# A change to a kernel

A Trainium2 kernel in Tile. Each change is traced through the code before it is run; then its result is given, and at the end why.

## The inputs

From the reference program:

~~~python
D_MODEL = 1024
BATCH = 1
SEQ = 512
DEPTH = 1
EPS = 1e-6
HG_HEADS = 4
HG_DK = 128
HG_DV = 128
HG_CHUNK = 64
HG_W = HG_HEADS * HG_DK
HG_VW = HG_HEADS * HG_DV
ATT_HEADS = 8
ATT_DH = 64
ATT_W = ATT_HEADS * ATT_DH
IDX_HEADS = 4
IDX_DH = 64
TOPK_MAX = 256
Q_BLOCK = 128
REL_BUCKETS = 32
REL_MAX_DIST = 128
PEER_HEADS = 8
PEER_NKEYS = 128
PEER_EXPERTS = PEER_NKEYS * PEER_NKEYS
PEER_QDIM = 256
PEER_HALF = PEER_QDIM // 2
PEER_TOPK = 16
PEER_TOKEN_BLOCK = 128
IN_SIZES = (HG_W, HG_W, HG_VW, HG_VW, ATT_W, ATT_DH, ATT_DH, IDX_HEADS * IDX_DH, IDX_DH, IDX_HEADS, D_MODEL, D_MODEL)
IN_WIDTH = sum(IN_SIZES)
kernel_name = "hybrid_hgrn2_dsa_peer_block"
_drawn_inputs = setup_inputs
def setup_inputs(seed: int = 0) -> dict:
    key = jax.random.key(seed)
    ks = jax.random.split(key, 20)
    f32 = jnp.float32
    nrm = lambda k, shape, scale: jax.random.normal(k, shape, f32) * scale
    return {
        "x": nrm(ks[0], (BATCH, SEQ, D_MODEL), 1.0),
        "norm_mix": 1.0 + nrm(ks[1], (DEPTH, D_MODEL), 0.02),
        "w_in": nrm(ks[2], (DEPTH, D_MODEL, IN_WIDTH), D_MODEL ** -0.5),
        "hg_lb": nrm(ks[3], (DEPTH + 1, HG_W), 0.1),
        "hg_norm": 1.0 + nrm(ks[4], (DEPTH, HG_HEADS, HG_DV), 0.02),
        "idx_k_norm_g": 1.0 + nrm(ks[5], (DEPTH, IDX_DH), 0.02),
        "idx_k_norm_b": nrm(ks[6], (DEPTH, IDX_DH), 0.01),
        "rel_bias": nrm(ks[7], (REL_BUCKETS, ATT_HEADS), 0.1),
        "w_up_a": nrm(ks[8], (DEPTH, HG_VW, D_MODEL), HG_VW ** -0.5),
        "w_up_b": nrm(ks[9], (DEPTH, ATT_W, D_MODEL), ATT_W ** -0.5),
        "w_out": nrm(ks[10], (DEPTH, D_MODEL, D_MODEL), D_MODEL ** -0.5),
        "norm_ffn": 1.0 + nrm(ks[11], (DEPTH, D_MODEL), 0.02),
        "peer_wq": nrm(ks[12], (DEPTH, D_MODEL, PEER_HEADS * PEER_QDIM), D_MODEL ** -0.5),
        "peer_keys": nrm(ks[13], (DEPTH, 2, PEER_HEADS, PEER_NKEYS, PEER_HALF), PEER_HALF ** -0.5),
        "peer_u": nrm(ks[14], (DEPTH, PEER_EXPERTS, D_MODEL), D_MODEL ** -0.5),
        "peer_v": nrm(ks[15], (DEPTH, PEER_EXPERTS, D_MODEL), PEER_HEADS ** -0.5),
        "norm_final": 1.0 + nrm(ks[16], (D_MODEL,), 0.02),
    }
def setup_inputs(seed=0):
    import zlib
    import numpy as np
    out = dict(_drawn_inputs(seed))
    spreads = {}
    factors = {'hg_lb': 5.051,
     'hg_norm': 10.28,
     'idx_k_norm_g': 173.44,
     'idx_k_norm_b': 200.0,
     'rel_bias': 17.319,
     'norm_final': 23.432,
     'norm_ffn': 9.371}
    for name, (base, spread) in spreads.items():
        noise = np.random.default_rng([zlib.crc32(name.encode()), seed]).standard_normal(out[name].shape)
        drawn = base * np.exp(spread * noise) if base else spread * noise
        out[name] = __import__('jax').numpy.asarray(drawn.astype(out[name].dtype))
    for name, factor in factors.items():
        out[name] = (out[name] * factor).astype(out[name].dtype)
    return out
~~~

## The kernel

This version passes the check below.

~~~python
import math
from contextlib import ExitStack
import numpy as np
import concourse.bass as bass
import concourse.tile as tile
from concourse import mybir
from concourse._compat import with_exitstack
F32 = mybir.dt.float32
F32R = mybir.dt.float32r
F16 = mybir.dt.float16
BF16 = mybir.dt.bfloat16
I32 = mybir.dt.int32
U32 = mybir.dt.uint32
U8 = mybir.dt.uint8
AF = mybir.ActivationFunctionType
OP = mybir.AluOpType
AX = mybir.AxisListType
PSUM = bass.MemoryType.PSUM
DRAM = bass.MemoryType.DRAM
S = 512
D = 1024
NB = 4
P = 128
EPS = 1e-6
NEG = -1.0e30
TAKEN = -3.0e38
HQ, HF, HI, HOG, AQ, AK, AV, IQ, IK, IW, GA, GB = (
    0, 512, 1024, 1536, 2048, 2560, 2624, 2688, 2944, 3008, 3012, 4036)
@with_exitstack
def trunk(ctx, tc, A, out, dbg=None):
    nc = tc.nc
    dve, act, pool, pe, sync = nc.vector, nc.scalar, nc.gpsimd, nc.tensor, nc.sync
    def dump(name, t):
        if dbg is not None and name in dbg:
            sync.dma_start(dbg[name], t)
    consts = ctx.enter_context(tc.tile_pool(name="consts", bufs=1))
    dram = ctx.enter_context(tc.tile_pool(name="dram", bufs=1, space=DRAM))
    def const(name, shape, dt, src, q=None):
        t = consts.tile(shape, dt, name=name)
        (q or act).dma_start(t, src)
        return t
    def bcast_row(name, src, n):
        t = consts.tile([P, n], F32, name=name)
        act.dma_start(t, bass.AP(tensor=src.tensor, offset=src.offset, ap=[[0, P], [1, n]]))
        return t
    half = consts.tile([P, 16], F32, name="half")
    pool.memset(half, -0.5)
    def rstd(pl, ss, n, k):
        ms = pl.tile([P, k], F32, name="rs_ms")
        dve.tensor_scalar(ms, ss, 1.0 / n, EPS, op0=OP.mult, op1=OP.add)
        r = pl.tile([P, k], F32, name="rs_r")
        pool.tensor_tensor(r, ms, half[:, :k], op=OP.pow)
        return r
    def mm3(ps, lhs, rhs, first, last, **kw):
        (lh, ll), (rh, rl) = lhs, rhs
        pe.matmul(ps, lh, rh, start=first, stop=False, **kw)
        pe.matmul(ps, lh, rl, start=False, stop=False, **kw)
        pe.matmul(ps, ll, rh, start=False, stop=last, **kw)
    wst = ctx.enter_context(tc.tile_pool(name="wst", reuse_waits="tile", bufs=2))
    bigs = ExitStack()
    big = bigs.enter_context(tc.tile_pool(name="big", reuse_waits="tile", bufs=1))
    yaT = big.tile([P, 4, S], F32, name="yaT")
    ybT = big.tile([P, 4, S], F32, name="ybT")
    late = ctx.enter_context(tc.tile_pool(name="late", reuse_waits="tile", side="right", bufs=1))
    gate_d = dram.tile([16, P, S], F32, name="gate_d")
    bias_d = dram.tile([P, 8, 640], F32, name="bias_d")
    pas = ExitStack()
    pa = pas.enter_context(tc.tile_pool(name="pa", reuse_waits="tile", bufs=1))
    wk = pas.enter_context(tc.tile_pool(name="wk", reuse_waits="tile", bufs=2))
    pxs = ExitStack()
    px = pxs.enter_context(tc.tile_pool(name="px", reuse_waits="tile", bufs=1))
    eks = ExitStack()
    ek = eks.enter_context(tc.tile_pool(name="ek", reuse_waits="tile", bufs=2))
    pps = ExitStack()
    pp = pps.enter_context(tc.tile_pool(name="pp", reuse_waits="tile", bufs=2, space=PSUM))
    def psum(shape, tag, bufs=2):
        return pp.tile(shape, F32, name="ps_" + tag, bufs=bufs)
    def weight(src, n=1024, q=None):
        raw = wst.tile([P, 1056], F32, name="w_raw", bufs=3)
        (q or sync).dma_start(raw[:, :n], src)
        hi = wst.tile([P, 1056], F32R, name="w_hi")
        act.copy(hi[:, :n], raw[:, :n])
        lo = wst.tile([P, 1056], F32R, name="w_lo")
        pace[0] = dve.tensor_tensor(lo[:, :n], raw[:, :n], hi[:, :n].bitcast(F32), op=OP.subtract)
        return hi[:, :n], lo[:, :n]
    pace = [None]
    def cut(w, c):
        return [z.rearrange("p (c m) -> p c m", c=c) for z in w]
    ident = const("ident", [P, P], F32, A["ident"], act)
    gmix = pa.tile([P, 8], F32, name="gmix")
    act.dma_start(gmix, A["gmix"])
    ones = pa.tile([P, P], F32, name="ones")
    pool.memset(ones, 1.0)
    xnH = px.tile([P, 8, S], F32R, name="xnH")
    xnL = px.tile([P, 8, S], F32R, name="xnL")
    xts = []
    for c in range(8):
        xt = ek.tile([P, S], F32, name="xt", bufs=8)
        sync.dma_start(xt, A["xT"][c])
        xts.append(xt)
        if c == 1:
            w_misc = weight(A["w_misc"], 1056)
    sqp = psum([P, S], "tr")
    for c in range(8):
        xt = xts[c]
        act.activation(xnH[:, c, :], xt, AF.Copy, scale=gmix[:, c:c + 1])
        dve.scalar_tensor_tensor(xnL[:, c, :], xt, gmix[:, c:c + 1], xnH[:, c, :].bitcast(F32), op0=OP.mult,
                                 op1=OP.subtract)
        sq = ek.tile([P, S], F32, name="sq", bufs=3)
        if c % 2:
            pool.tensor_tensor(sq, xt, xt, op=OP.mult)
        else:
            act.activation(sq, xt, AF.Square)
        pe.matmul(sqp, ones, sq, start=(c == 0), stop=(c == 7))
    sqs = ek.tile([P, NB, P], F32, name="sqs", bufs=1)
    act.copy(sqs, sqp.rearrange("p (b t) -> p b t", b=NB))
    ps = psum([P, NB, P], "tr")
    for b in range(NB):
        pe.transpose(ps[:, b, :], sqs[:, b, :], ident)
    rn = pa.tile([P, NB], F32, name="rn")
    dve.tensor_scalar(rn, ps[:, :, 0], 1.0 / D, EPS, op0=OP.mult, op1=OP.add)
    pool.tensor_tensor(rn, rn, half[:, :NB], op=OP.pow)
    rb = px.tile([P, S], F32, name="rb")
    ps = psum([P, NB, P], "tr")
    for b in range(NB):
        pe.matmul(ps[:, b, :], rn[:, b:b + 1].to_broadcast([P, P]), ident, start=True, stop=True)
    act.copy(rb, ps.rearrange("p b t -> p (b t)"))
    hgm = pa.tile([P, 8, P], U8, name="hgm")
    hgf = ek.tile([P, 8, P], F32, name="hgf", bufs=1)
    act.dma_start(hgf, A["hgmask"])
    pool.tensor_copy(hgm, hgf)
    gn = px.tile([P, 512], F32, name="gn")
    act.dma_start(gn, bass.AP(tensor=A["hg_norm"].tensor, offset=A["hg_norm"].offset, ap=[[0, P], [1, 512]]))
    ikgb = pa.tile([P, 2, 64], F32, name="ikgb")
    act.dma_start(ikgb[:, 0, :], bass.AP(tensor=A["ikg"].tensor, offset=A["ikg"].offset, ap=[[0, P], [1, 64]]))
    act.dma_start(ikgb[:, 1, :], bass.AP(tensor=A["ikb"].tensor, offset=A["ikb"].offset, ap=[[0, P], [1, 64]]))
    cmask = pa.tile([P, P], F32, name="cmask")
    act.dma_start(cmask, A["cmask"])
    lbr = pa.tile([P, 2, 4], F32, name="lbr")
    act.dma_start(lbr, A["hg_lb"])
    lbm = pa.tile([P, 4], F32, name="lbm")
    dve.tensor_tensor(lbm, lbr[:, 0, :], lbr[:, 1, :], op=OP.max)
    dve.tensor_tensor(lbr, lbr, lbm[:, None, :].to_broadcast([P, 2, 4]), op=OP.subtract)
    act.activation(lbr, lbr, AF.Exp)
    dve.tensor_tensor(lbm, lbr[:, 0, :], lbr[:, 1, :], op=OP.add)
    dve.reciprocal(lbm, lbm)
    lb = pa.tile([P, 4], F32, name="lb")
    dve.tensor_tensor(lb, lbr[:, 0, :], lbm, op=OP.mult)
    oml = pa.tile([P, 4], F32, name="oml")
    dve.tensor_scalar(oml, lb, -1.0, 1.0, op0=OP.mult, op1=OP.add)
    buck = ek.tile([32, 640], F32, name="buck", bufs=1)
    act.dma_start(buck, A["buck"])
    relb = ek.tile([32, 8], F32, name="relb", bufs=1)
    act.dma_start(relb, A["rel_bias"])
    brow = px.tile([8, 640], F32, name="brow")
    for u0, u1 in ((0, 512), (512, 640)):
        ps = psum([P, 512], "tr")
        pe.matmul(ps[:8, :u1 - u0], relb, buck[:, u0:u1], start=True, stop=True)
        act.copy(brow[:, u0:u1], ps[:8, :u1 - u0])
    dve.memset(brow[:, 512:640], NEG)
    eks.close()
    hks = ExitStack()
    hk = hks.enter_context(tc.tile_pool(name="hk", reuse_waits="tile", bufs=2))
    def proj_T(off, evac, t0=0):
        hi, lo = cut(weight(A["wT_%d" % off]), 8)
        ps = psum([P, S], "mm")
        for c in range(8):
            mm3(ps[:, :S - t0], (hi[:, c, :], lo[:, c, :]), (xnH[:, c, t0:], xnL[:, c, t0:]), c == 0, c == 7)
        evac(ps[:, :S - t0])
    def proj_N(name, evac):
        for g in range(2):
            pss = [psum([P, 2, 256], "mm") for _ in range(2)]
            for k in range(2):
                hi, lo = cut(weight(A["%s_%d_%d" % (name, g, k)]), 4)
                for b in range(NB):
                    bs = slice(b * P, (b + 1) * P)
                    for c in range(4):
                        cc = k * 4 + c
                        mm3(pss[b // 2][:, b % 2, :], (xnH[:, cc, bs], xnL[:, cc, bs]), (hi[:, c, :], lo[:, c, :]),
                            cc == 0 and b % 2 == 0, cc == 7 and b % 2 == 1, skip_group_check=True)
            for q in range(2):
                evac(g, q, pss[q])
    misc = pa.tile([P, NB, 132], F32, name="misc")
    hi, lo = cut(w_misc, 8)
    for b in range(NB):
        ps = psum([P, S], "mm")
        for c in range(8):
            bs = slice(b * P, (b + 1) * P)
            mm3(ps[:, :132], (xnH[:, c, bs], xnL[:, c, bs]), (hi[:, c, :], lo[:, c, :]), c == 0, c == 7)
        act.activation(misc[:, b, :], ps[:, :132], AF.Copy, scale=rn[:, b:b + 1])
    av = misc[:, :, 0:64]
    iw = pa.tile([P, NB, 4], F32, name="iw")
    dve.tensor_scalar(iw, misc[:, :, 128:132], 0.5, None, op0=OP.mult)
    ikc = wk.tile([P, NB, 64], F32, name="t2k", bufs=4)
    iks = hk.tile([P, NB], F32, name="iks", bufs=1)
    ikq = wk.tile([P, NB, 64], F32, name="t2k", bufs=4)
    dve.tensor_reduce(iks, misc[:, :, 64:128], axis=AX.X, op=OP.add)
    dve.tensor_scalar(iks, iks, 1.0 / 64, None, op0=OP.mult)
    dve.tensor_tensor(ikc, misc[:, :, 64:128], iks[:, :, None].to_broadcast([P, NB, 64]), op=OP.subtract)
    dve.tensor_tensor(ikq, ikc, ikc, op=OP.mult)
    iks2 = hk.tile([P, NB], F32, name="iks2", bufs=1)
    dve.tensor_reduce(iks2, ikq, axis=AX.X, op=OP.add)
    ikr = rstd(wk, iks2, 64, NB)
    ikn = wk.tile([P, NB, 2, 64], F32, name="t2k", bufs=4)
    dve.tensor_tensor(ikc, ikc, ikr[:, :, None].to_broadcast([P, NB, 64]), op=OP.mult)
    dve.tensor_tensor(ikc, ikc, ikgb[:, 0:1, :].to_broadcast([P, NB, 64]), op=OP.mult)
    for j in range(2):
        dve.tensor_tensor(ikn[:, :, j, :], ikc, ikgb[:, 1:2, :].to_broadcast([P, NB, 64]), op=OP.add)
    ikT = pa.tile([P, S], F32, name="ikT")
    ps = psum([P, S], "tr")
    for b in range(NB):
        pe.transpose(ps[:, b * P:(b + 1) * P], ikn[:, b].rearrange("p a e -> p (a e)"), ident)
    act.copy(ikT, ps)
    iqT = pa.tile([P, 2, 384], F32, name="iqT")
    for j in range(2):
        proj_T(IQ + j * P, lambda ps, j=j: dve.tensor_tensor(iqT[:, j, :], ps, rb[:, P:], op=OP.mult), t0=P)
    selm = {}
    def select(b):
        n = (b + 1) * P
        sc = wk.tile([P, S], F32, name="isc")[:, :n]
        for j in range(4):
            o = (j % 2) * 64
            ps = psum([P, S], "at", 1)
            pe.matmul(ps[:, :n], iqT[o:o + 64, j // 2, (b - 1) * P:b * P], ikT[o:o + 64, :n], start=True, stop=True)
            rl = wk.tile([P, S], F32, name="t2k", bufs=4)
            act.activation(rl[:, :n], ps[:, :n], AF.Relu, scale=0.125)
            if j == 0:
                dve.tensor_scalar(sc, rl[:, :n], iw[:, b, 0:1], 0.0, op0=OP.mult, op1=OP.add)
            else:
                dve.scalar_tensor_tensor(sc, rl[:, :n], iw[:, b, j:j + 1], sc, op0=OP.mult, op1=OP.add)
        dve.tensor_tensor(sc[:, n - P:], sc[:, n - P:], cmask, op=OP.add)
        for i in range(16):
            mx = wk.tile([P, 8], F32, name="mx")
            dve.max(mx, sc)
            dve.match_replace(sc, mx, sc, TAKEN)
        selm[b] = pa.tile([P, n], BF16, name="selm%d" % b)
        dve.tensor_scalar(selm[b], sc, -2.0e38, NEG, op0=OP.is_gt, op1=OP.mult)
    identb = pa.tile([P, P], BF16, name="identb")
    dve.tensor_copy(identb, ident)
    vv = hk.tile([P, NB, 512], F32, name="vv", bufs=1)
    gs = hk.tile([P, NB, 512], F32, name="gs", bufs=1)
    OFF = {(0, 1): 0, (2, 3): 1, (0, 2): 2, (0, 3): 3, (1, 2): 4, (1, 3): 5}
    def hg_proj(h):
        qt = hk.tile([P, S], F32, name="hq")
        ft = hk.tile([P, S], F32, name="hf")
        kt = hk.tile([P, S], F32, name="hkt")
        qp = hk.tile([P, S], F32, name="hqp")
        def evq(ps):
            sg = wk.tile([P, S], F32, name="t2k", bufs=4)
            dve.tensor_tensor(qt, ps, rb, op=OP.mult)
            act.activation(sg, qt, AF.Sigmoid)
            dve.tensor_tensor(qt, qt, sg, op=OP.mult)
        def evf(ps):
            dve.tensor_tensor(ft, ps, rb, op=OP.mult)
            act.activation(ft, ft, AF.Sigmoid)
            dve.tensor_scalar(ft, ft, oml[:, h:h + 1], lb[:, h:h + 1], op0=OP.mult, op1=OP.add)
            dve.tensor_scalar(kt, ft, -1.0, 1.0, op0=OP.mult, op1=OP.add)
        proj_T(HQ + h * P, evq)
        proj_T(HF + h * P, evf)
        dve.tensor_tensor(qp, qt, ft, op=OP.mult)
        return qt, ft, kt, qp
    def step(kt, qp, tt, T, c, toff):
        n = S // (2 * c)
        Tv = T[:, toff:toff + 2 * n].rearrange("p (n two) -> p n two", two=2)
        kv = kt.rearrange("p (n two c) -> p n two c", two=2, c=c)
        qv = qp.rearrange("p (n two c) -> p n two c", two=2, c=c)
        dve.tensor_tensor(kv[:, :, 0, :], kv[:, :, 0, :], Tv[:, :, 1:2].to_broadcast([P, n, c]), op=OP.mult)
        dve.tensor_tensor(qv[:, :, 1, :], qv[:, :, 1, :], Tv[:, :, 0:1].to_broadcast([P, n, c]), op=OP.mult)
        noff = 0 if c == 1 else toff + 2 * n
        if n > 1:
            dve.tensor_tensor(tt[:, noff:noff + n], Tv[:, :, 0], Tv[:, :, 1], op=OP.mult)
        return tt, noff
    def hg_chain(h, tiles):
        qt, ft, kt, qp = tiles
        tt = hk.tile([P, S], F32, name="htt")
        acc = hk.tile([P, NB, P], F32, name="hacc")
        pool.memset(acc, 0.0)
        ao = hk.tile([P, 6, P], F32, name="hao", bufs=1)
        T, toff = ft, 0
        for l in range(8):
            q = qt if l == 0 else qp
            ps = psum([P, NB, P], "hg")
            for b in range(NB):
                bs = slice(b * P, (b + 1) * P)
                pe.matmul(ps[:, b, :], kt[:, bs], q[:, bs], start=True, stop=True)
            dve.copy_predicated(acc, hgm[:, l:l + 1, :].to_broadcast([P, NB, P]), ps)
            if l > 0:
                T, toff = step(kt, qp, tt, T, 1 << (l - 1), toff)
        ps = psum([P, NB, P], "hg")
        for i, (s, t) in enumerate(((0, 1), (2, 3))):
            pe.matmul(ps[:, i, :], kt[:, s * P:(s + 1) * P], qp[:, t * P:(t + 1) * P], start=True, stop=True)
        act.copy(ao[:, 0:2, :], ps[:, 0:2, :])
        T, toff = step(kt, qp, tt, T, P, toff)
        ps = psum([P, NB, P], "hg")
        for s in range(2):
            pe.matmul(ps[:, 2 * s:2 * s + 2, :], kt[:, s * P:(s + 1) * P], qp[:, 256:], start=True, stop=True)
        act.copy(ao[:, 2:6, :], ps)
        po = psum([P, NB, P], "hg")
        for b in range(NB):
            for s in range(b + 1):
                pe.matmul(po[:, b, :], acc[:, b, :] if s == b else ao[:, OFF[s, b], :],
                          vv[:, s, h * P:(h + 1) * P], start=(s == 0), stop=(s == b))
        o2 = wk.tile([P, NB, P], F32, name="t2k", bufs=4)
        act.activation(o2, po, AF.Square)
        ss = wk.tile([P, NB], F32, name="hss")
        dve.tensor_reduce(ss, o2, axis=AX.X, op=OP.add)
        r = rstd(wk, ss, P, NB)
        dve.tensor_tensor(o2, po, r[:, :, None].to_broadcast([P, NB, P]), op=OP.mult)
        dve.tensor_tensor(o2, o2, gs[:, :, h * P:(h + 1) * P], op=OP.mult)
        ps = psum([P, NB, P], "tr")
        for b in range(NB):
            pe.transpose(ps[:, b, :], o2[:, b, :], ident)
        act.copy(yaT[:, h, :], ps.rearrange("p b t -> p (b t)"))
    def ev_og(g, q, ps):
        sg = wk.tile([P, 2, 256], F32, name="t2k", bufs=4)
        og = wk.tile([P, 2, 256], F32, name="t2k", bufs=4)
        for i in range(2):
            act.activation(og[:, i, :], ps[:, i, :], AF.Copy, scale=rn[:, 2 * q + i:2 * q + i + 1])
        act.activation(sg, og, AF.Sigmoid)
        dve.tensor_tensor(sg, og, sg, op=OP.mult)
        dve.tensor_tensor(gs[:, 2 * q:2 * q + 2, g * 256:g * 256 + 256], sg,
                          gn[:, None, g * 256:g * 256 + 256].to_broadcast([P, 2, 256]), op=OP.mult)
    def gate(m):
        def evg(ps):
            g = wk.tile([P, S], F32, name="t2k", bufs=4)
            dve.tensor_tensor(g, ps, rb, op=OP.mult)
            act.activation(g, g, AF.Sigmoid)
            sync.dma_start(gate_d[m], g)
        proj_T(GA + m * P, evg)
    akT = pa.tile([P, S], F32, name="akT")
    aqT = pa.tile([P, 4, S], F32, name="aqT")
    att = {}
    aks = [None]
    def attend(b, h):
        n = (b + 1) * P
        if h == 0:
            att[b] = psum([P, 8, 64], "yb", 1), wk.tile([P, 8], F32, name="rs")
        py, rs = att[b]
        o = (h % 2) * 64
        bt = aks[0].tile([P, S], F32, name="bt", bufs=3)
        act.dma_start(bt[:, :n], bass.AP(tensor=bias_d.tensor, offset=bias_d.offset + 640 * h + 127 + S - n,
                                         ap=[[8 * 640 - 1, P], [1, n]]))
        ps = psum([P, S], "hg")
        pe.matmul(ps[:, :n], aqT[o:o + 64, h // 2, b * P:(b + 1) * P], akT[o:o + 64, :n], start=True, stop=(b < 1))
        if b >= 1:
            pe.matmul(ps[:, :n], identb, selm[b], start=False, stop=True)
        lg = aks[0].tile([P, S], F32, name="lg", bufs=3)
        mx = wk.tile([P, 1], F32, name="lmx")
        dve.tensor_tensor_reduce(out=lg[:, :n], in0=ps[:, :n], in1=bt[:, :n], scale=1.0, scalar=-3.0e38,
                                 op0=OP.add, op1=OP.max, accum_out=mx)
        dve.tensor_scalar(mx, mx, -1.0, None, op0=OP.mult)
        act.activation(lg[:, :n], lg[:, :n], AF.Exp, bias=mx, accum_out=rs[:, h:h + 1])
        ps = psum([P, NB, P], "tr")
        for s in range(b + 1):
            pe.transpose(ps[:, s, :], lg[:, s * P:(s + 1) * P], ident)
        pt = aks[0].tile([P, NB, P], F32, name="pt", bufs=3)
        act.copy(pt[:, :b + 1, :], ps[:, :b + 1, :])
        for s in range(b + 1):
            pe.matmul(py[:, h, :], pt[:, s, :], av[:, s, :], start=(s == 0), stop=(s == b))
        if h < 7:
            return
        dve.reciprocal(rs, rs)
        yt = wk.tile([P, 8, 64], F32, name="t2k", bufs=4)
        dve.tensor_tensor(yt, py, rs[:, :, None].to_broadcast([P, 8, 64]), op=OP.mult)
        yf = yt.rearrange("p h e -> p (h e)")
        ps = psum([P, NB, P], "tr")
        for c in range(4):
            pe.transpose(ps[:, c, :], yf[:, c * P:(c + 1) * P], ident)
        act.copy(ybT[:, :, b * P:(b + 1) * P], ps)
    select(1)
    def ev_v(g, q, ps):
        for b in (2 * q, 2 * q + 1):
            act.activation(vv[:, b, g * 256:g * 256 + 256], ps[:, b % 2, :], AF.Copy, scale=rn[:, b:b + 1])
    proj_N("w_hi", ev_v)
    h0 = hg_proj(0)
    sync.dma_start(bias_d.rearrange("t h u -> h t u"), brow[:, None, :].to_broadcast([8, P, 640]))
    proj_N("w_hog", ev_og)
    h1 = hg_proj(1)
    hg_chain(0, h0)
    proj_T(AK, lambda ps: dve.tensor_tensor(akT, ps, rb, op=OP.mult))
    for j in range(4):
        proj_T(AQ + j * P, lambda ps, j=j: dve.scalar_tensor_tensor(aqT[:, j, :], ps, 0.125, rb, op0=OP.mult,
                                                                     op1=OP.mult))
    h2 = hg_proj(2)
    hg_chain(1, h1)
    for m in range(0, 2):
        gate(m)
    h3 = hg_proj(3)
    hg_chain(2, h2)
    for m in range(2, 5):
        gate(m)
    hg_chain(3, h3)
    for m in range(5, 8):
        gate(m)
    hks.close()
    akst = ExitStack()
    aks[0] = akst.enter_context(tc.tile_pool(name="ak", reuse_waits="tile", bufs=3))
    select(2)
    for i in range(32):
        if i == 6:
            select(3)
        attend(i // 8, i % 8)
        if i % 4 == 3:
            gate(8 + i // 4)
    akst.close()
    pxs.close()
    pas.close()
    x2 = late.tile([P, NB, D], F32, name="x2")
    gffn = late.tile([P, D], F32, name="gffn")
    gfin = late.tile([P, D], F32, name="gfin")
    for t, n in ((gffn, "norm_ffn"), (gfin, "norm_final")):
        act.dma_start(t, bass.AP(tensor=A[n].tensor, offset=A[n].offset, ap=[[0, P], [1, D]]))
    for b in range(NB):
        act.dma_start(x2[:, b, :], A["x"][b * P:(b + 1) * P, :])
    xf0 = late.tile([P, D], F32, name="xf0")
    eidx = late.tile([P, P], I32, name="eidx")
    gw0 = late.tile([P, P], F32, name="gw0")
    iw12 = late.tile([P, 3, 3, P], F32, name="iw12")
    NT = 3 * P
    xfs = ctx.enter_context(tc.tile_pool(name="xfs", reuse_waits="tile", side="right", bufs=1))
    xfH = xfs.tile([P, 8, S], F32R, name="xfH")
    xfL = xfs.tile([P, 8, S], F32R, name="xfL")
    mps = ExitStack()
    mp = mps.enter_context(tc.tile_pool(name="mp", reuse_waits="tile", side="right", bufs=2))
    yH = mp.tile([P, 8, S], F32R, name="yH", bufs=1)
    yL = mp.tile([P, 8, S], F32R, name="yL", bufs=1)
    hH = mp.tile([P, 8, S], F32R, name="hH", bufs=1)
    hL = mp.tile([P, 8, S], F32R, name="hL", bufs=1)
    for br, y in enumerate((yaT, ybT)):
        for c in range(4):
            k = br * 4 + c
            act.copy(yH[:, k, :], y[:, c, :])
            dve.tensor_tensor(yL[:, k, :], y[:, c, :], yH[:, k, :].bitcast(F32), op=OP.subtract)
    for m in range(8):
        hi, lo = cut(weight(A["w_up"][m]), 8)
        gt = mp.tile([P, 2, S], F32, name="gt")
        act.dma_start(gt, gate_d.rearrange("(two m) p t -> m p two t", two=2)[m])
        for br in range(2):
            ps = psum([P, S], "mm")
            for c in range(4):
                k = br * 4 + c
                mm3(ps, (hi[:, k, :], lo[:, k, :]), (yH[:, k, :], yL[:, k, :]), c == 0, c == 3)
            dve.tensor_tensor(gt[:, br, :], ps, gt[:, br, :], op=OP.mult)
        ht = mp.tile([P, S], F32, name="ht")
        dve.tensor_tensor(ht, gt[:, 0, :], gt[:, 1, :], op=OP.add)
        act.copy(hH[:, m, :], ht)
        dve.tensor_tensor(hL[:, m, :], ht, hH[:, m, :].bitcast(F32), op=OP.subtract)
    for n in range(2):
        wo = [psum([P, 512], "hg") for _ in range(2)] + [psum([P, 512], "mm") for _ in range(2)]
        for k in range(4):
            hi, lo = cut(weight(A["w_out"][n, k]), 2)
            for b in range(NB):
                bs = slice(b * P, (b + 1) * P)
                for c in range(2):
                    cc = k * 2 + c
                    mm3(wo[b], (hH[:, cc, bs], hL[:, cc, bs]), (hi[:, c, :], lo[:, c, :]), cc == 0, cc == 7)
        for b in range(NB):
            xs = x2[:, b, n * 512:(n + 1) * 512]
            dve.tensor_tensor(xs, wo[b], xs, op=OP.add)
    mps.close()
    rks = ExitStack()
    rk = rks.enter_context(tc.tile_pool(name="rk", reuse_waits="tile", side="right", bufs=2))
    iota = rk.tile([P, 17], F32, name="iota", bufs=1)
    act.dma_start(iota, A["iota"][:, :17])
    for b in range(NB):
        xf = xf0 if b == 0 else rk.tile([P, D], F32, name="xf")
        ss = rk.tile([P, 1], F32, name="fss")
        act.activation(xf, x2[:, b, :], AF.Square, accum_out=ss)
        r = rstd(rk, ss, D, 1)
        dve.scalar_tensor_tensor(xf, x2[:, b, :], r, gffn, op0=OP.mult, op1=OP.mult)
        for c4 in range(2):
            ps = psum([P, 4, P], "tr")
            for j in range(4):
                c = c4 * 4 + j
                pe.transpose(ps[:, j, :], xf[:, c * P:(c + 1) * P], ident)
            cs = slice(c4 * 4, c4 * 4 + 4)
            dh = xfH[:, cs, b * P:(b + 1) * P]
            act.copy(dh, ps)
            dve.tensor_tensor(xfL[:, cs, b * P:(b + 1) * P], ps, dh.bitcast(F32), op=OP.subtract)
    def scores(m):
        hi, lo = cut(weight(A["peer_wq"][m]), 8)
        kT = rk.tile([P, P], F32, name="kT")
        act.dma_start(kT, A["keysT"][:, m, :])
        ps = psum([P, S], "mm")
        for c in range(8):
            mm3(ps, (hi[:, c, :], lo[:, c, :]), (xfH[:, c, :], xfL[:, c, :]), c == 0, c == 7)
        qT = rk.tile([P, S], F32, name="qT")
        act.copy(qT, ps)
        ps = psum([P, NB, P], "tr")
        for b in range(NB):
            pe.matmul(ps[:, b, :], qT[:, b * P:(b + 1) * P], kT, start=True, stop=True)
        sc = rk.tile([P, NB, P], F32, name="sc", bufs=6)
        act.copy(sc, ps)
        return sc
    def top16(trip):
        for val, pos, s in trip:
            dve.max(val[:, 0:8], s)
        for val, pos, s in trip:
            dve.max_index(pos[:, 0:8], val[:, 0:8], s)
        for val, pos, s in trip:
            dve.match_replace(s, val[:, 0:8], s, TAKEN)
        for val, pos, s in trip:
            dve.max(val[:, 8:16], s)
        for val, pos, s in trip:
            dve.max_index(pos[:, 8:16], val[:, 8:16], s)
    def picks(h, sc2):
        v1 = rk.tile([P, NB, 2, 16], F32, name="v1")
        ii = rk.tile([P, NB, 2, 16], U32, name="ii")
        for z in range(2):
            top16([(v1[:, b, z, :], ii[:, b, z, :], sc2[z][:, b, :]) for b in range(NB)])
        fi = rk.tile([P, NB, 2, 17], F32, name="fi")
        dve.tensor_copy(fi[:, :, 0, 1:], ii[:, :, 0, :])
        dve.tensor_copy(fi[:, :, 0, 0:1], ii[:, :, 0, 0:1])
        dve.tensor_copy(fi[:, :, 1, :16], ii[:, :, 1, :])
        cand = rk.tile([P, NB, 17, 8], F32, name="cand")
        dve.tensor_tensor(cand[:, :, 0:2, :].rearrange("p i r b -> p i (r b)"), v1[:, :, 1, :],
                          v1[:, :, 0, 0:1].to_broadcast([P, NB, 16]), op=OP.add)
        dve.tensor_tensor(cand[:, :, 2:, :], v1[:, :, 0, 1:, None].to_broadcast([P, NB, 15, 8]),
                          v1[:, :, 1, None, 0:8].to_broadcast([P, NB, 15, 8]), op=OP.add)
        tv = rk.tile([P, NB, 16], F32, name="tv")
        tp = rk.tile([P, NB, 16], U32, name="tp")
        top16([(tv[:, b, :], tp[:, b, :], cand[:, b].rearrange("p r b -> p (r b)")) for b in range(NB)])
        ab = rk.tile([P, 2, NB, 16], U32, name="ab")
        dve.tensor_scalar(ab[:, 0], tp, 3, None, op0=OP.logical_shift_right)
        dve.tensor_scalar(ab[:, 1], tp, 7, None, op0=OP.bitwise_and)
        abf = rk.tile([P, 2, NB, 16], F32, name="abf")
        dve.tensor_copy(abf, ab)
        r1 = rk.tile([P, NB, 16], F32, name="r1")
        dve.tensor_scalar(r1, abf[:, 0], 1.0, 8.0, op0=OP.is_equal, op1=OP.mult)
        dve.tensor_tensor(abf[:, 1], abf[:, 1], r1, op=OP.add)
        e12 = rk.tile([P, 2, NB, 16], F32, name="e12")
        for z in range(2):
            n = 17 - z
            oh = rk.tile([P, NB, 16, 17], F32, name="oh")[:, :, :, :n]
            dve.tensor_tensor(oh, abf[:, z, :, :, None].to_broadcast([P, NB, 16, n]),
                              iota[:, None, None, :n].to_broadcast([P, NB, 16, n]), op=OP.is_equal)
            dve.tensor_tensor(oh, oh, fi[:, :, z, None, :n].to_broadcast([P, NB, 16, n]), op=OP.mult)
            dve.tensor_reduce(e12[:, z], oh, axis=AX.X, op=OP.add)
        nm = rk.tile([P, NB, 16], F32, name="nm")
        dve.tensor_tensor(nm, tv, tv[:, :, 0:1].to_broadcast([P, NB, 16]), op=OP.subtract)
        act.activation(nm, nm, AF.Exp)
        ws = rk.tile([P, NB], F32, name="ws")
        dve.tensor_reduce(ws, nm, axis=AX.X, op=OP.add)
        dve.reciprocal(ws, ws)
        hs = slice(h * 16, (h + 1) * 16)
        dve.scalar_tensor_tensor(eidx[:, hs], e12[:, 0, 0], 128.0, e12[:, 1, 0], op0=OP.mult, op1=OP.add)
        dve.tensor_tensor(gw0[:, hs], nm[:, 0, :], ws[:, 0:1].to_broadcast([P, 16]), op=OP.mult)
        for z in range(2):
            act.copy(iw12[:, :, z, hs], e12[:, z, 1:, :])
        dve.tensor_tensor(iw12[:, :, 2, hs], nm[:, 1:, :], ws[:, 1:, None].to_broadcast([P, 3, 16]), op=OP.mult)
    LEAD = 80
    UPRE = 24
    TG, QJ = 32, 4
    NG = NT // TG
    g_d = dram.tile([NG, P, P, TG], F32, name="g_d")
    h_d = dram.tile([LEAD, P, NT], F32, name="h_d")
    def u_chunk(j, ps):
        hi, lo = cut(weight(A["uT"][j]), 8)
        for c in range(8):
            mm3(ps[:, :NT], (hi[:, c, :], lo[:, c, :]), (xfH[:, c, P:], xfL[:, c, P:]), c == 0, c == 7)
        hgt = wst.tile([P, NT], F32, name="hg", bufs=3)
        act.activation(hgt, ps[:, :NT], AF.Gelu)
        if j < LEAD:
            sync.dma_start(h_d[j], hgt)
        return hgt
    for h in range(8):
        sc2 = [scores(2 * h), scores(2 * h + 1)]
        for j in range(h * UPRE // 8, (h + 1) * UPRE // 8):
            u_chunk(j, psum([P, 512], "hg"))
        picks(h, sc2)
    rks.close()
    bigs.close()
    pps.close()
    up = ctx.enter_context(tc.tile_pool(name="up", reuse_waits="tile", bufs=2, space=PSUM))
    gp = ctx.enter_context(tc.tile_pool(name="gp", reuse_waits="tile", bufs=4))
    wk = ctx.enter_context(tc.tile_pool(name="wk4", reuse_waits="tile", bufs=2))
    hh = wk.tile([P, P], F32, name="hh", bufs=1)
    ah = wk.tile([P, P], F32, name="ah", bufs=1)
    scr = wk.tile([P, D], F32, name="scr", bufs=1)
    def row(tab, k):
        g = gp.tile([P, D], F32, name="row")
        pool.indirect_dma_start(out=g, out_offset=None, in_=A[tab],
                                in_offset=bass.IndirectOffsetOnAxis(ap=eidx[:, k:k + 1], axis=0))
        return g
    def u_row(k):
        dve.tensor_tensor_reduce(out=scr, in0=row("peer_u", k), in1=xf0, scale=1.0, scalar=0.0, op0=OP.mult,
                                 op1=OP.add, accum_out=hh[:, k:k + 1])
        if k == P - 1:
            act.activation(ah, hh, AF.Gelu)
            dve.tensor_tensor(ah, ah, gw0, op=OP.mult)
    def v_row(k):
        if k == 0:
            dve.tensor_scalar(acc, row("peer_v", k), ah[:, k:k + 1], None, op0=OP.mult)
        else:
            dve.scalar_tensor_tensor(acc, row("peer_v", k), ah[:, k:k + 1], acc, op0=OP.mult, op1=OP.add)
    def finish(b, src, wk):
        o = wk.tile([P, D], F32, name="o_fin", bufs=2)
        for n, s in enumerate(src):
            w = D // len(src)
            dve.tensor_tensor(o[:, n * w:(n + 1) * w], s, x2[:, b, n * w:(n + 1) * w], op=OP.add)
        ss = wk.tile([P, 1], F32, name="ss")
        act.activation(scr, o, AF.Square, accum_out=ss)
        r = rstd(wk, ss, D, 1)
        dve.scalar_tensor_tensor(o, o, r, gfin, op0=OP.mult, op1=OP.mult)
        sync.dma_start(out[b * P:(b + 1) * P, :], o)
    with ExitStack() as st:
        gt = st.enter_context(tc.tile_pool(name="gt", reuse_waits="tile", bufs=1))
        gq = st.enter_context(tc.tile_pool(name="gq", reuse_waits="tile", bufs=2))
        gps = st.enter_context(tc.tile_pool(name="gps", reuse_waits="tile", bufs=2, space=PSUM))
        iof = gt.tile([P, P], F32, name="iof")
        act.dma_start(iof, A["iota"])
        io16 = gt.tile([P, P], F16, name="io16")
        dve.tensor_copy(io16, iof)
        TB = 8
        def g_block(b):
            ps = gps.tile([P, 512], F32, name="ps_g")
            for z in range(3):
                pe.transpose(ps[:, z * P:(z + 1) * P], iw12[:, b, z, :], ident)
            i12 = gq.tile([P, 2, P], F16, name="i12")
            act.copy(i12, ps[:, :2 * P].rearrange("p (z t) -> p z t", z=2))
            wt = gq.tile([P, 3, P], F32, name="wt")
            act.activation(wt[:, 2, :], ps[:, 2 * P:3 * P], AF.Copy, scale=16384.0)
            wh = gq.tile([P, P], F16, name="wh")
            act.copy(wh, wt[:, 2, :])
            act.copy(wt[:, 0, :], wh)
            dve.tensor_tensor(wt[:, 1, :], wt[:, 2, :], wt[:, 0, :], op=OP.subtract)
            return i12, wt
        def g_group(b, state, t0):
            i12, wt = state
            if t0 % TG == 0:
                stgs[0] = gt.tile([P, P, TG], F32, name="stg", bufs=3)
            stg = stgs[0]
            o = []
            for z in range(2):
                oz = gq.tile([P, TB, P], F16, name="o%d" % z)
                dve.tensor_tensor(oz, io16[:, None, :].to_broadcast([P, TB, P]),
                                  i12[:, z, t0:t0 + TB, None].to_broadcast([P, TB, P]), op=OP.is_equal)
                o.append(oz)
            ow = gq.tile([P, 2, TB, P], F16, name="ow")
            for k in range(TB):
                act.activation(ow[:, 0, k, :], o[1][:, k, :], AF.Copy, scale=wt[:, 0, t0 + k:t0 + k + 1])
            dve.tensor_tensor(ow[:, 1], o[1], wt[:, 1, t0:t0 + TB, None].to_broadcast([P, TB, P]), op=OP.mult)
            for q in range(TB // 4):
                ps = gps.tile([P, 4, P], F32, name="ps_g")
                for k4 in range(4):
                    k = q * 4 + k4
                    for z in range(2):
                        pe.matmul(ps[:, k4, :], o[0][:, k, :], ow[:, z, k, :], start=(z == 0), stop=(z == 1))
                t4 = t0 % TG + q * 4
                act.copy(stg[:, :, t4:t4 + 4].rearrange("p j t -> p t j"), ps)
        stgs = [None]
        rows = list(range(P))
        work = [(b, t0) for b in range(3) for t0 in range(0, P, TB)]
        state = {}
        for j in range(UPRE, LEAD):
            u_chunk(j, up.tile([P, 512], F32, name="ps_u"))
            for _ in range(len(work) if j == LEAD - 1 else 1):
                if not work:
                    break
                b, t0 = work.pop(0)
                if t0 == 0:
                    state[b] = g_block(b)
                g_group(b, state[b], t0)
                if (t0 + TB) % TG == 0:
                    sync.dma_start(g_d[b * (P // TG) + t0 // TG], stgs[0])
            with tc.issue_after(pace[0].ins):
                u_row(rows.pop(0))
    vt = ctx.enter_context(tc.tile_pool(name="vt", reuse_waits="tile", bufs=2))
    vs = ctx.enter_context(tc.tile_pool(name="vs", reuse_waits="tile", bufs=3))
    vp = ctx.enter_context(tc.tile_pool(name="vp", reuse_waits="tile", bufs=1, space=PSUM))
    acc = vs.tile([P, D], F32, name="acc", bufs=1)
    accs = [[vp.tile([P, 512], F32, name="acc_%d_%d" % (b, n)) for n in range(2)] for b in range(3)]
    v3 = A["peer_v"].rearrange("(i j) d -> i j d", j=P)
    gq_t = [None]
    def v_chunk(j, hgt, first, last):
        raw = vt.tile([P, D], F32, name="v_raw")
        act.dma_start(raw, v3[:, j, :])
        vh = vt.tile([P, D], F32R, name="v_hi")
        act.copy(vh, raw)
        vl = vt.tile([P, D], F32R, name="v_lo")
        pace[0] = dve.tensor_tensor(vl, raw, vh.bitcast(F32), op=OP.subtract)
        if hgt is None:
            hgt = vs.tile([P, NT], F32, name="hgr")
            act.dma_start(hgt, h_d[j])
        if j % QJ == 0:
            gq_t[0] = vs.tile([P, NG, QJ, TG], F32, name="gj", bufs=2)
            act.dma_start(gq_t[0], g_d[:, :, j:j + QJ, :].rearrange("g i j t -> i g j t"))
        gj = vs.tile([P, NT], F32, name="aj")
        dve.scalar_tensor_tensor(gj.rearrange("p (g t) -> p g t", t=TG), gq_t[0][:, :, j % QJ, :], 1.0 / 16384,
                                 hgt.rearrange("p (g t) -> p g t", t=TG), op0=OP.mult, op1=OP.mult)
        aH = vs.tile([P, NT], F32R, name="aH")
        act.copy(aH, gj)
        aL = vs.tile([P, NT], F32R, name="aL")
        dve.tensor_tensor(aL, gj, aH.bitcast(F32), op=OP.subtract)
        for b in range(3):
            bs = slice(b * P, (b + 1) * P)
            for n in range(2):
                ns = slice(n * 512, (n + 1) * 512)
                mm3(accs[b][n], (aH[:, bs], aL[:, bs]), (vh[:, ns], vl[:, ns]), first, last)
    order = list(range(LEAD, P)) + list(range(LEAD))
    vrows = list(range(P))
    nxt = u_chunk(LEAD, up.tile([P, 512], F32, name="ps_u"))
    due = 0
    for q, j in enumerate(order):
        cur, nxt = nxt, None
        if q + 1 < P and order[q + 1] >= LEAD:
            nxt = u_chunk(order[q + 1], up.tile([P, 512], F32, name="ps_u"))
        v_chunk(j, cur, q == 0, q == P - 1)
        due += 2.7 if q < P - LEAD else 1.1
        with tc.issue_after(pace[0].ins):
            while due >= 1:
                due -= 1
                if rows:
                    u_row(rows.pop(0))
                elif vrows:
                    v_row(vrows.pop(0))
    while vrows:
        v_row(vrows.pop(0))
    finish(0, [acc], vs)
    for b in range(3):
        finish(b + 1, accs[b], vs)
def _buckets():
    u = np.arange(640)
    n = np.maximum(511 - u, 0)
    nf = np.maximum(n, 1).astype(np.float32)
    large = 16 + (np.log(nf / np.float32(16)) / np.float32(math.log(128 / 16)) * np.float32(16)).astype(np.int32)
    large = np.minimum(large, 31)
    bk = np.where(n < 16, n, large)
    m = np.zeros((32, 640), np.float32)
    m[bk, u] = 1.0
    return m
def _hgmask():
    s = np.arange(P)[:, None]
    t = np.arange(P)[None, :]
    m = np.zeros((P, 8, P), np.float32)
    m[:, 0, :] = s == t
    for l in range(1, 8):
        c = 1 << (l - 1)
        m[:, l, :] = ((s // c) % 2 == 0) & (t // c == s // c + 1)
    return m
def layouts(i):
    c = np.ascontiguousarray
    w = i["w_in"][0]
    def kc(cols):
        n = cols.shape[1]
        k = cols.shape[0] // P
        return c(cols.reshape(k, P, n).transpose(1, 0, 2).reshape(P, k * n))
    a = {
        "x": c(i["x"][0]),
        "xT": c(i["x"][0].T.reshape(8, P, S)),
        "gmix": c(i["norm_mix"][0].reshape(8, P).T),
        "hg_lb": c(i["hg_lb"].reshape(2, 4, P).transpose(2, 0, 1)),
        "hg_norm": c(i["hg_norm"][0].reshape(512)),
        "ikg": c(i["idx_k_norm_g"][0]),
        "ikb": c(i["idx_k_norm_b"][0]),
        "rel_bias": c(i["rel_bias"]),
        "norm_ffn": c(i["norm_ffn"][0]),
        "norm_final": c(i["norm_final"]),
        "peer_u": c(i["peer_u"][0]),
        "uT": c(i["peer_u"][0].reshape(P, P, 8, P).transpose(1, 3, 2, 0).reshape(P, P, 1024)),
        "peer_v": c(i["peer_v"][0]),
        "keysT": c(i["peer_keys"][0].transpose(3, 1, 0, 2).reshape(P, 16, P)),
        "peer_wq": np.stack([kc(i["peer_wq"][0][:, m * P:(m + 1) * P]) for m in range(16)]),
        "w_up": np.stack([np.concatenate([kc(i[n][0][:, m * P:(m + 1) * P]) for n in ("w_up_a", "w_up_b")], axis=1)
                          for m in range(8)]),
        "w_out": np.stack([np.stack([kc(i["w_out"][0][k * 256:(k + 1) * 256, n * 512:(n + 1) * 512])
                                     for k in range(4)]) for n in range(2)]),
        "w_misc": kc(np.concatenate([w[:, AV:AV + 64], w[:, IK:IK + 64], w[:, IW:IW + 4]], axis=1)),
        "ident": np.eye(P, dtype=np.float32),
        "cmask": np.where(np.arange(P)[None, :] > np.arange(P)[:, None], np.float32(NEG), np.float32(0.0)),
        "hgmask": _hgmask(),
        "buck": _buckets(),
        "iota": np.tile(np.arange(P, dtype=np.float32), (P, 1)),
    }
    for o in ([HQ + k * P for k in range(4)] + [HF + k * P for k in range(4)] + [AQ + k * P for k in range(4)]
              + [IQ, IQ + P] + [GA + k * P for k in range(16)]):
        a["wT_%d" % o] = kc(w[:, o:o + P])
    a["wT_%d" % AK] = kc(np.concatenate([w[:, AK:AK + 64]] * 2, axis=1))
    for n, o in (("w_hi", HI), ("w_hog", HOG)):
        for g in range(2):
            for k in range(2):
                a["%s_%d_%d" % (n, g, k)] = kc(w[k * 512:(k + 1) * 512, o + g * 256:o + (g + 1) * 256])
    return a
def kernel(**inputs):
    import concourse.bacc as _bacc
    from concourse.bass_utils import run_bass_kernel_spmd as _run
    arrays = layouts({k: np.asarray(v) for k, v in inputs.items()})
    nc = _bacc.Bacc("TRN2", target_bir_lowering=False, num_devices=1)
    aps = {n: nc.dram_tensor("in_" + n, a.shape, mybir.dt.from_np(a.dtype), kind="ExternalInput").ap()
           for n, a in arrays.items()}
    out = nc.dram_tensor("out", (S, D), F32, kind="ExternalOutput").ap()
    with tile.TileContext(nc) as tc:
        trunk(tc, aps, out)
    r = _run(nc, [{"in_" + n: a for n, a in arrays.items()}], core_ids=[0])
    return r.results[0]["out"].reshape(1, S, D)
~~~

## The check

Each version is built for the chip and then run in the instruction-level simulator with its race detector on. The run must end, and the outputs must be finite and agree with the reference within bounds. A version can fail by a data race, a semaphore race, a deadlock, NaN or inf, wrong values, a read of memory that it has not written, or a refusal by the build. The simulator fills memory that was never written with NaN and refuses most reads of bytes that still belong to an earlier tile. Tile gives a tile its slot at its first write; tiles of one tag take their slots in the order in which the code first writes them, while other ready work may be reordered; a deadlock over slots is found when the kernel is built. The race detector takes semaphore waits and drains, with what follows from them, as order. Queue order serves between TensorE's matmuls and transposes, except in the row-tile case below; on another engine it does not order a compute instruction's write after an earlier compute instruction's read, whatever the distance. It also counts as data races, when nothing orders them, two engines on one PSUM bank and 32-partition quadrant, reads included; two matmuls from different row tiles of one tiling mode into one bank and quadrant; and two Pool instructions in which different Q7 cores both read or both write the same 16 partitions, the cores being counted from each operand's start partition. A wait on an engine's compute instruction covers its earlier compute instructions. Most reads of SBUF or PSUM bytes last written under another tensor's name are refused, padding included.

## Change 1, to the kernel above

~~~diff
--- before.py
+++ after.py
@@ -77,13 +77,13 @@
         return pp.tile(shape, F32, name="ps_" + tag, bufs=bufs)
     def weight(src, n=1024, q=None):
         raw = wst.tile([P, 1056], F32, name="w_raw", bufs=3)
-        (q or sync).dma_start(raw[:, :n], src)
+        pace[1] = (q or sync).dma_start(raw[:, :n], src)
         hi = wst.tile([P, 1056], F32R, name="w_hi")
         act.copy(hi[:, :n], raw[:, :n])
         lo = wst.tile([P, 1056], F32R, name="w_lo")
         pace[0] = dve.tensor_tensor(lo[:, :n], raw[:, :n], hi[:, :n].bitcast(F32), op=OP.subtract)
         return hi[:, :n], lo[:, :n]
-    pace = [None]
+    pace = [None, None]
     def cut(w, c):
         return [z.rearrange("p (c m) -> p c m", c=c) for z in w]
     ident = const("ident", [P, P], F32, A["ident"], act)
@@ -125,10 +125,6 @@
     for b in range(NB):
         pe.matmul(ps[:, b, :], rn[:, b:b + 1].to_broadcast([P, P]), ident, start=True, stop=True)
     act.copy(rb, ps.rearrange("p b t -> p (b t)"))
-    hgm = pa.tile([P, 8, P], U8, name="hgm")
-    hgf = ek.tile([P, 8, P], F32, name="hgf", bufs=1)
-    act.dma_start(hgf, A["hgmask"])
-    pool.tensor_copy(hgm, hgf)
     gn = px.tile([P, 512], F32, name="gn")
     act.dma_start(gn, bass.AP(tensor=A["hg_norm"].tensor, offset=A["hg_norm"].offset, ap=[[0, P], [1, 512]]))
     ikgb = pa.tile([P, 2, 64], F32, name="ikgb")
@@ -136,6 +132,10 @@
     act.dma_start(ikgb[:, 1, :], bass.AP(tensor=A["ikb"].tensor, offset=A["ikb"].offset, ap=[[0, P], [1, 64]]))
     cmask = pa.tile([P, P], F32, name="cmask")
     act.dma_start(cmask, A["cmask"])
+    hgm = pa.tile([P, 8, P], U8, name="hgm")
+    hgf = ek.tile([P, 8, P], F32, name="hgf", bufs=1)
+    act.dma_start(hgf, A["hgmask"])
+    act.copy(hgm, hgf)
     lbr = pa.tile([P, 2, 4], F32, name="lbr")
     act.dma_start(lbr, A["hg_lb"])
     lbm = pa.tile([P, 4], F32, name="lbm")
@@ -286,20 +286,24 @@
             dve.copy_predicated(acc, hgm[:, l:l + 1, :].to_broadcast([P, NB, P]), ps)
             if l > 0:
                 T, toff = step(kt, qp, tt, T, 1 << (l - 1), toff)
+            yield
         ps = psum([P, NB, P], "hg")
         for i, (s, t) in enumerate(((0, 1), (2, 3))):
             pe.matmul(ps[:, i, :], kt[:, s * P:(s + 1) * P], qp[:, t * P:(t + 1) * P], start=True, stop=True)
         act.copy(ao[:, 0:2, :], ps[:, 0:2, :])
         T, toff = step(kt, qp, tt, T, P, toff)
+        yield
         ps = psum([P, NB, P], "hg")
         for s in range(2):
             pe.matmul(ps[:, 2 * s:2 * s + 2, :], kt[:, s * P:(s + 1) * P], qp[:, 256:], start=True, stop=True)
         act.copy(ao[:, 2:6, :], ps)
+        yield
         po = psum([P, NB, P], "hg")
         for b in range(NB):
             for s in range(b + 1):
                 pe.matmul(po[:, b, :], acc[:, b, :] if s == b else ao[:, OFF[s, b], :],
                           vv[:, s, h * P:(h + 1) * P], start=(s == 0), stop=(s == b))
+        yield
         o2 = wk.tile([P, NB, P], F32, name="t2k", bufs=4)
         act.activation(o2, po, AF.Square)
         ss = wk.tile([P, NB], F32, name="hss")
@@ -372,25 +376,32 @@
         for b in (2 * q, 2 * q + 1):
             act.activation(vv[:, b, g * 256:g * 256 + 256], ps[:, b % 2, :], AF.Copy, scale=rn[:, b:b + 1])
     proj_N("w_hi", ev_v)
+    def together(*gens):
+        gens = list(gens)
+        while gens:
+            for g in list(gens):
+                if next(g, g) is g:
+                    gens.remove(g)
+    def spread(units, every):
+        for i, u in enumerate(units):
+            for _ in range(every - 1):
+                yield
+            u()
+            yield
     h0 = hg_proj(0)
-    sync.dma_start(bias_d.rearrange("t h u -> h t u"), brow[:, None, :].to_broadcast([8, P, 640]))
     proj_N("w_hog", ev_og)
+    with tc.issue_after(pace[1].ins):
+        sync.dma_start(bias_d.rearrange("t h u -> h t u"), brow[:, None, :].to_broadcast([8, P, 640]))
     h1 = hg_proj(1)
-    hg_chain(0, h0)
-    proj_T(AK, lambda ps: dve.tensor_tensor(akT, ps, rb, op=OP.mult))
-    for j in range(4):
-        proj_T(AQ + j * P, lambda ps, j=j: dve.scalar_tensor_tensor(aqT[:, j, :], ps, 0.125, rb, op0=OP.mult,
-                                                                     op1=OP.mult))
+    def ev_aq(j):
+        return lambda ps: dve.scalar_tensor_tensor(aqT[:, j, :], ps, 0.125, rb, op0=OP.mult, op1=OP.mult)
+    units = [lambda: proj_T(AK, lambda ps: dve.tensor_tensor(akT, ps, rb, op=OP.mult))]
+    units += [lambda j=j: proj_T(AQ + j * P, ev_aq(j)) for j in range(4)]
+    together(hg_chain(0, h0), hg_chain(1, h1), spread(units, 2))
     h2 = hg_proj(2)
-    hg_chain(1, h1)
-    for m in range(0, 2):
-        gate(m)
     h3 = hg_proj(3)
-    hg_chain(2, h2)
-    for m in range(2, 5):
-        gate(m)
-    hg_chain(3, h3)
-    for m in range(5, 8):
+    together(hg_chain(2, h2), hg_chain(3, h3), spread([lambda m=m: gate(m) for m in range(6)], 2))
+    for m in range(6, 8):
         gate(m)
     hks.close()
     akst = ExitStack()
~~~

### Trace

**Step 1. The diff, hunk by hunk.**
- `weight`: stores the load's instruction in `pace[1]`. The w_raw/w_hi/w_lo tags keep 3/2/2 slots.
- `pace = [None, None]`: one more entry.
- `hgm`/`hgf`: the block moves below `cmask`, and the float-to-U8 conversion moves from Pool to `act.copy(hgm, hgf)`.
- `hg_chain`: becomes a generator. There is one `yield` per trip of the 8-trip loop, then one after each of the (0,1),(2,3) stage, the `ao[:, 2:6, :]` stage and the `po` matmuls. It touches PSUM tag "hg" (2 slots) and SBUF tags htt, hacc, hao.
- Main sequence: `together` and `spread` interleave two chains with projections. The `bias_d` DMA moves after `proj_N("w_hog", ...)`, under `tc.issue_after(pace[1].ins)`. Gates are regrouped as 6 inside and 2 after.

**Step 2. `pace[1]`.** The list is created after `def weight` but before the first call, `w_misc = weight(A["w_misc"], 1056)`. Every call in the program uses sync, because no caller passes `q`. At the `issue_after`, `pace[1]` is the load of `w_hog_1_1`, also on sync. The edge runs from an earlier sync DMA to the later `bias_d` store. That load needs a w_raw slot, which earlier act and DVE work frees without touching `bias_d`. No cycle arises here.

**Step 3. `bias_d` readers.** `attend` reads `bias_d` after the store in code order, well after both `together` calls, so the tracked dependency on that DRAM tile stays. `brow` lives in px, which closes after `akst.close()`. This closes.

**Step 4. `hgm`.** `hgf` is [P, 8, P] fp32 in SBUF, filled by the act-queue DMA, and read by a ScalarE copy into U8 in SBUF. ScalarE reads and writes SBUF, and the values are 0 or 1, so the conversion is exact. The PSUM narrow-write hazard does not apply. The first reader is `dve.copy_predicated(acc, hgm[:, l:l + 1, :]...)`, much later. `hgf` belongs to ek, and its use precedes `eks.close()`. Legal and written before read.

**Step 5. Generator mechanics.** `next(g, g) is g` is true only on exhaustion, so every generator runs to its end. Each chain has 8 + 3 = 11 yields, so its twelfth trip executes the `o2` tail. `spread(units, 2)` with 5 units gives 5 × 2 = 10 trips, then ends on the eleventh. With 6 gates it gives 12. The lambdas bind `j=j` and `m=m`, and `ev_aq(j)` closes over its own j. All five units and all eight gates run.

**Step 6. Which tiles are live for two chains?** `hg_proj` makes hq, hf, hkt, hqp with the default bufs=2 of hk, so h0 and h1 fit together. h2 and h3 follow after the first pair finishes. htt and hacc also have 2 slots. The next line is `ao = hk.tile([P, 6, P], F32, name="hao", bufs=1)`. The diff does not alter it: the hunk in `hg_chain` begins below it, and the old and new starts are both 286. One slot therefore serves two interleaved chains. Question: does the second `ao` get its slot while the first still has readers to come?

**Step 7. Trips 1 and 8.** Trip 1: chain 0 writes a "hg" tile with four matmuls, `copy_predicated` reads it, and it yields. Chain 1 does the same with the other slot. The spread generator only yields. Each bank frees after its `copy_predicated`. Trip 8 (l = 7) has the same pattern with `step(kt, qp, tt, T, 64, toff)` at the end. acc0 and acc1 have both been written by then. No `ao` has been written, so no hao slot is taken yet.

**Step 8. Trip 9.** Chain 0 writes PSUM tile A ("hg"), then `act.copy(ao[:, 0:2, :], ps[:, 0:2, :])` takes the only hao slot for ao0. A frees. Chain 1 writes PSUM tile B, then its own `act.copy(ao[:, 0:2, :], ...)` is the first write of ao1. It needs the hao slot. ao0 still has `act.copy(ao[:, 2:6, :], ps)` and the `po` matmuls ahead, so its release cannot have come. ao1 waits, and B stays occupied because its only reader is that copy.

**Step 9. Could reordering of other ready work rescue it?** Assume the scheduler lets chain 0 run past the blocked copy. Trip 10: chain 0 takes "hg" tile C in the slot A left, its copy to ao0[2:6] runs, and C frees. Chain 1 then takes tile D in that slot. Its inputs kt1 and qp1 come from `step`, which depends on B's matmuls and not on ao1. D's only reader is `act.copy(ao[:, 2:6, :], ps)` of chain 1, which targets ao1 and waits too. The two "hg" slots now hold B and D.

**Step 10. Trip 11.** Chain 0 needs `po = psum([P, NB, P], "hg")`, first written after D in code order, and tiles of one tag are first written in that order. It cannot jump ahead of D.
- po0 waits for B or D to free.
- B and D wait for the copies into ao1.
- ao1 waits for the release of ao0.
- ao0 is released only after po0's matmuls, which read `ao[:, OFF[s, b], :]`.

That is a closed cycle, even with the freest reordering. If ScalarE instead kept code order, ao1's copy would block ao0[2:6] directly and the cycle would be shorter.

**Step 11. Other users of the slots.** The interleaved `proj_T` units use tag "mm" and the gates use t2k, so neither frees an "hg" bank or the hao slot. PSUM stays at tr 2 + mm 2 + hg 2 + at 1 + yb 1 = 8 banks, leaving no spare slot for "hg". The t2k tag has four slots: a chain tail uses one and a gate one, each released by its own reader.

**Step 12. Weighing.** The `issue_after` edge, the act copy to U8 and the generator counts all hold. The single hao slot against two chains, joined with two "hg" banks, is a wait cycle on every schedule and arises in the first `together`. No numerical fault can be met earlier, because slot allocation happens as the kernel is built. The forecast is a deadlock over slots, reported by the build.

Verdict before the run: it deadlocks (chance of passing: 3 in 100).

### Result

The version deadlocked.

~~~text
DeadlockException: Deadlock detected!
Tile hacc_1652 (needed by I-1653, InstMemset from kernel.py::277) is waiting for a slot of tag 'hacc' (without tag= or offset=, a tile's tag is its name) of pool 'hk' (bufs=2); all of that tag's slots are held by hacc_1120, hacc_1130.
Tile ps_at_2163 (needed by I-2164, InstMatmult from kernel.py::224) is waiting for a slot of tag 'ps_at' (without tag= or offset=, a tile's tag is its name) of pool 'pp' (bufs=1); all of that tag's slots are held by ps_at_2158.
Tile hao_1132 (needed by I-1403, InstTensorCopy from kernel.py::293) is waiting for a slot of tag 'hao' (without tag= or offset=, a tile's tag is its name) of pool 'hk' (bufs=1); all of that tag's slots are held by hao_1122.
Tile ps_hg_1447 (needed by I-1448, InstMatmult from kernel.py::304) is waiting for a slot of tag 'ps_hg' (without tag= or offset=, a tile's tag is its name) of pool 'pp' (bufs=2); all of that tag's slots are held by ps_hg_1400, ps_hg_1411.
Tile ps_mm_1837 (needed by I-1838, InstMatmult from kernel.py::56) is waiting for a slot of tag 'ps_mm' (without tag= or offset=, a tile's tag is its name) of pool 'pp' (bufs=2); all of that tag's slots are held by ps_mm_1695, ps_mm_1766.
Tile w_hi_1961 (needed by I-1962, InstTensorCopy from kernel.py::82) is waiting for a slot of tag 'w_hi' (without tag= or offset=, a tile's tag is its name) of pool 'wst' (bufs=2); all of that tag's slots are held by w_hi_1833, w_hi_1904.
Tile w_raw_2118 (needed by I-2119, InstDMACopy from kernel.py::80) is waiting for a slot of tag 'w_raw' (without tag= or offset=, a tile's tag is its name) of pool 'wst' (bufs=3); all of that tag's slots are held by w_raw_1959, w_raw_2048, w_raw_2083.
If the tiles on a line above must be live at the same time, raise bufs= for their tag or give some of them another tag.
  line 803, in kernel: with tile.TileContext(nc) as tc:
~~~

## Trying a fix

Steps 8 to 10 found it: hao_1132 waits at I-1403, line 293, behind hao_1122, while ps_hg_1400 and ps_hg_1411 fill the "hg" slots that ps_hg_1447, line 304, needs. One repair is to supply one hao slot per interleaved chain.

~~~diff
--- before.py
+++ after.py
@@ -276,5 +276,5 @@
         acc = hk.tile([P, NB, P], F32, name="hacc")
         pool.memset(acc, 0.0)
-        ao = hk.tile([P, 6, P], F32, name="hao", bufs=1)
+        ao = hk.tile([P, 6, P], F32, name="hao", bufs=2)
         T, toff = ft, 0
         for l in range(8):
~~~

With two slots, both copies into ao run, each "hg" bank frees through its own reader, and po0 and po1 take the two banks until their tails. The second pair reuses slots already released. The cost is 3072 bytes per partition; the tally at the hk peak, with late reserved, comes to about 207600 of about 212800 bytes, so it should fit. A tighter real limit or a hidden race is the remaining risk. Chance of passing: 89 in 100.

The patched version passed the check.

The run confirms that a second hao slot clears the build and that the whole change then passes, though the patched version was not run on a chip. The patch cures the fault for the check and keeps the overlap of the two chains. It gives up 3072 bytes per partition. The run shows that this fits, but not the tally of about 207600 bytes itself. No other place needs mending.

## Why change 1 failed

The rule comes from the message and the check's text: a tile waits for a slot of its tag, and tiles of one tag are first written in code order. A tile that stays live across a `yield` can therefore make the other chain wait for its slot. That wait becomes a deadlock when the holder's remaining work needs something that the waiting chain keeps, here the two "hg" banks. One slot per chain in flight removes the wait.

In the passing kernel the single slot was safe because `hg_chain` was a plain function that ran to its end before the next call, so all readers of one `ao` preceded the next one's first write in the code.

On a chip. The build stops while the instructions are being ordered, so no program exists and nothing reaches a chip.

The trace in hindsight. The forecast of a deadlock was right, and for the right cause; steps 8 to 10 decided it. Recounts hold: 11 yields per chain, 10 for five units, 12 for six gates, and 2+2+2+1+1 = 8 PSUM banks. The pass of the patched version, which differs from the failing one only in the hao line, leaves no fault for this check in `issue_after(pace[1].ins)`, the ScalarE copy into `hgm` or the generators, though no run tested any of them alone. The trace named no second fault, and none appeared.

To carry over. When sequential calls are turned into interleaved generators, list every tile that one instance holds across a `yield` and compare its tag's `bufs` with the number of instances live at once, an inherited `bufs=1` first. Then follow which other shared slots, in PSUM or SBUF, the blocked instance keeps, and whether the holder needs them before it can release its own.
